# A change to a kernel

A Trainium2 kernel in raw Bass. Each change is traced through the code before it is run; then its result is given, and at the end why.

## The inputs

From the reference program:

~~~python
D_MODEL = 1024
BATCH = 1
SEQ = 256
DEPTH = 2
HEAD_DIM = 64
ROPE_THETA = 10000.0
EPS = 1e-6
SWA_WIDTH = D_MODEL // 2
SWA_Q_HEADS = SWA_WIDTH // HEAD_DIM
SWA_KV_HEADS = SWA_Q_HEADS // 4
SWA_GROUP = SWA_Q_HEADS // SWA_KV_HEADS
WINDOW = 128
BLOCK = 128
DIFF_V_DIM = 2 * HEAD_DIM
DIFF_WIDTH = D_MODEL - SWA_WIDTH
DIFF_HEADS = DIFF_WIDTH // DIFF_V_DIM
MIX_WIDTH = SWA_WIDTH + DIFF_WIDTH
COL_QA = SWA_Q_HEADS * HEAD_DIM
COL_KA = SWA_KV_HEADS * HEAD_DIM
COL_VA = SWA_KV_HEADS * HEAD_DIM
COL_QD = DIFF_HEADS * 2 * HEAD_DIM
COL_KD = DIFF_HEADS * 2 * HEAD_DIM
COL_VD = DIFF_HEADS * DIFF_V_DIM
IN_COLS = COL_QA + COL_KA + COL_VA + COL_QD + COL_KD + COL_VD
SPLITS = [COL_QA, COL_QA + COL_KA, COL_QA + COL_KA + COL_VA,
          COL_QA + COL_KA + COL_VA + COL_QD,
          COL_QA + COL_KA + COL_VA + COL_QD + COL_KD]
D_FF = 3584
N_EXPERTS = 8
TOP_K = 2
MOE_ROWS = 256
N_DENSE = (DEPTH + 1) // 2
N_MOE = DEPTH // 2
N_MOD = 6
def setup_inputs(seed: int = 0) -> dict:
    key = jax.random.key(seed)
    ks = jax.random.split(key, 24)
    f32 = jnp.float32
    nrm = lambda k, shape, s: jax.random.normal(k, shape, f32) * s
    D, F, E = D_MODEL, D_FF, N_EXPERTS
    return {
        "x": nrm(ks[0], (BATCH, SEQ, D), 1.0),
        "c": nrm(ks[1], (BATCH, D), 1.0),
        "positions": jnp.broadcast_to(jnp.arange(SEQ, dtype=jnp.int32)[None, :], (BATCH, SEQ)),
        "ada_w": nrm(ks[2], (DEPTH, D, N_MOD * D), D ** -0.5),
        "ada_b": nrm(ks[3], (DEPTH, N_MOD * D), 0.02),
        "norm_mix_g": 1.0 + nrm(ks[4], (DEPTH, D), 0.02),
        "norm_ffn_g": 1.0 + nrm(ks[5], (DEPTH, D), 0.02),
        "w_in": nrm(ks[6], (DEPTH, D, IN_COLS), D ** -0.5),
        "w_out": nrm(ks[7], (DEPTH, MIX_WIDTH, D), MIX_WIDTH ** -0.5),
        "sink": nrm(ks[8], (DEPTH, SWA_Q_HEADS), 0.5),
        "lam_q1": nrm(ks[9], (DEPTH, HEAD_DIM), 0.1),
        "lam_k1": nrm(ks[10], (DEPTH, HEAD_DIM), 0.1),
        "lam_q2": nrm(ks[11], (DEPTH, HEAD_DIM), 0.1),
        "lam_k2": nrm(ks[12], (DEPTH, HEAD_DIM), 0.1),
        "subln_g": 1.0 + nrm(ks[13], (DEPTH, DIFF_V_DIM), 0.02),
        "ffn_w_gate": nrm(ks[14], (N_DENSE, D, F), D ** -0.5),
        "ffn_w_up": nrm(ks[15], (N_DENSE, D, F), D ** -0.5),
        "ffn_w_down": nrm(ks[16], (N_DENSE, F, D), F ** -0.5),
        "router_w": nrm(ks[17], (N_MOE, D, E), D ** -0.5),
        "moe_w_gate": nrm(ks[18], (N_MOE, E, D, F), D ** -0.5),
        "moe_w_up": nrm(ks[19], (N_MOE, E, D, F), D ** -0.5),
        "moe_w_down": nrm(ks[20], (N_MOE, E, F, D), F ** -0.5),
        "final_g": 1.0 + nrm(ks[21], (D,), 0.02),
    }
def setup_inputs(seed=0):
    import zlib
    import numpy as np
    out = dict(_drawn_inputs(seed))
    spreads = {}
    factors = {'norm_mix_g': 2.72,
     'sink': 64.0,
     'lam_q1': 4.274,
     'lam_q2': 2.974,
     'subln_g': 3.343,
     'final_g': 7.581}
    for name, (base, spread) in spreads.items():
        noise = np.random.default_rng([zlib.crc32(name.encode()), seed]).standard_normal(out[name].shape)
        drawn = base * np.exp(spread * noise) if base else spread * noise
        out[name] = __import__('jax').numpy.asarray(drawn.astype(out[name].dtype))
    for name, factor in factors.items():
        out[name] = (out[name] * factor).astype(out[name].dtype)
    return out
~~~

## The kernel

This version passes the check below. Parts that the changes do not touch are left out, as marked.

~~~python
import collections
import math
from contextlib import ExitStack
import numpy as np
import concourse.bass as bass
from concourse import mybir
ALU = mybir.AluOpType
ACT = mybir.ActivationFunctionType
AX_X = mybir.AxisListType.X
F32 = mybir.dt.float32
F32R = mybir.dt.float32r
I32 = mybir.dt.int32
U32 = mybir.dt.uint32
P = 128
D = 1024
SEQ = 256
DEPTH = 2
NT = SEQ // P
# ... lines 19 to 21 left out
EPS = 1e-6
# ... lines 23 to 29 left out
HB = BLOCK // 2
# ... lines 31 to 42 left out
RING = 3
# ... lines 44 to 75 left out
HU = 256
# ... lines 77 to 133 left out
    queue, loads, before, plan = list(FIRST_USE), [0] * RAWS, [None] * RAWS, {}
# ... lines 135 to 139 left out
        before[b] = g
# ... lines 141 to 165 left out
LAST_BANK = (2, 3, 6, 7)
# ... lines 167 to 217 left out
def tiles_of(n):
    return (1, 0) if n == 2 * DEPTH else (0, 1)
class Count:
    def __init__(self, sem):
        self.sem, self.n = sem, 0
# ... lines 223 to 226 left out
def plan_ring():
# ... lines 228 to 232 left out
    def mixer(layer, at):
# ... lines 234 to 239 left out
        one, two = (last + 1) % RING, (last + 2) % RING
        for slot, (of, n) in zip((one, two) + SPARE + (one, two, last, SPARE[0]), ADA_LATER[layer]):
# ... lines 242 to 259 left out
def build(nc, x_in, c_in, positions, inv_freq, ada_w, ada_b, mix_g, ffn_g, w_in, w_out, sink,
# ... lines 261 to 263 left out
    with ExitStack() as ctx:
# ... lines 265 to 285 left out
        xn = place("xn", [P, NT, D], F32)
# ... lines 287 to 302 left out
        fing = place("fing", [P, D], F32)
# ... lines 304 to 311 left out
        lamv = place("lamv", [P, 4, DEPTH * HEAD], F32, at + 13312)
        subg = place("subg", [P, DEPTH, P], F32, at + 15360)
# ... lines 314 to 324 left out
        m_act = place("m_act", [P, 4, 512], F32, at)
# ... lines 326 to 331 left out
        before = place("before", [P, P], F32)
# ... lines 333 to 343 left out
        sinks = place("sinks", [P, DEPTH * N_WIN], F32)
        negsink = place("negsink", [P, DEPTH * N_WIN], F32)
        lams = place("lams", [P, 2, DEPTH], F32)
        lame = place("lame", [P, 2, DEPTH], F32)
        neglam = place("neglam", [P, DEPTH], F32)
        at_subgs = region(DEPTH * P * 4)
        subgs = place("subgs", [P, DEPTH, P], F32, at_subgs)
# ... lines 351 to 359 left out
        modc = place("modc", [P, DEPTH, 6, KD], F32)
        A = place("A", [P, DEPTH, 2, KD], F32)
        half_neg = place("half_neg", [P, 8], F32)
        ssq = place("ssq", [P, NT], F32)
        ms = place("ms", [P, NT], F32)
        rstd = place("rstd", [P, NT], F32)
# ... lines 366 to 433 left out
        ps = ctx.enter_context(nc.psum_tensor("ps", [P, 8, 512], F32))
        def sem(name):
            return ctx.enter_context(nc.semaphore(name))
        w_loaded = [sem(f"w_loaded{i}") for i in range(RING + 2)]
        rows_loaded, x_loaded = sem("rows_loaded"), sem("x_loaded")
        consts_loaded, late_loaded, steps_loaded = sem("consts_loaded"), sem("late_loaded"), sem("steps_loaded")
        bias_loaded, table_ready = sem("bias_loaded"), sem("table_ready")
        setup_done, vec_silu, vec_ps, vec_cols = sem("setup_done"), sem("vec_silu"), sem("vec_ps"), sem("vec_cols")
        arg_ready, sin_done, lam_dot, lam_exp = sem("arg_ready"), sem("sin_done"), sem("lam_dot"), sem("lam_exp")
        hi_done, lo_done, parts_used = sem("hi_done"), sem("lo_done"), sem("parts_used")
        half_loaded, lead_mod, lead_turned, lead_ps = (
            sem("half_loaded"), sem("lead_mod"), sem("lead_turned"), sem("lead_ps"))
        ada_summed, ada_rows = sem("ada_summed"), sem("ada_rows")
        ada_used, mod_ready, cols_ps, cols_ready = sem("ada_used"), sem("mod_ready"), sem("cols_ps"), sem("cols_ready")
        gate_mix, gate_ff = sem("gate_mix"), sem("gate_ff")
        sq_done, ms_done, rstd_done, xn_done = sem("sq_done"), sem("ms_done"), sem("rstd_done"), sem("xn_done")
        tr_ps, tr_copied, tr_hi, tr_lo = sem("tr_ps"), sem("tr_copied"), sem("tr_hi"), sem("tr_lo")
        proj_ps, rope_done = sem("proj_ps"), sem("rope_done")
        qkT_ps, qkT_even, qkT_odd = sem("qkT_ps"), sem("qkT_even"), sem("qkT_odd")
        s_ps, max_done, exp_done, probs_done = sem("s_ps"), sem("max_done"), sem("exp_done"), sem("probs_done")
        pt_ps, pt_done, o_ps, o_done = sem("pt_ps"), sem("pt_done"), sem("o_ps"), sem("o_done")
        dsq_done, dms_done, drstd_done, mix_done = sem("dsq_done"), sem("dms_done"), sem("drstd_done"), sem("mix_done")
        wo_ps, x_mixed = sem("wo_ps"), sem("x_mixed")
        gu_ps, silu_done, act_done = sem("gu_ps"), sem("silu_done"), sem("act_done")
        at_ps, at_hi, at_lo = sem("at_ps"), sem("at_hi"), sem("at_lo")
        x_ffn, tile_ps = sem("x_ffn"), sem("tile_ps")
        router_ready, shift_ps, logit_ps = sem("router_ready"), sem("shift_ps"), sem("logit_ps")
        logit_copied, logit_rows = sem("logit_copied"), sem("logit_rows")
        ffn_sq, xt_ps, xt_done = sem("ffn_sq"), sem("xt_ps"), sem("xt_done")
        first_gathered, first_rows = sem("first_gathered"), sem("first_rows")
        gap_ready, gap_exp, chosen_ready, pos_ps = (
            sem("gap_ready"), sem("gap_exp"), sem("chosen_ready"), sem("pos_ps"))
# ... lines 466 to 471 stand in the diff
        main = signals("m_", m_loaded)
        over = signals("o_", [sem(f"o_loaded{i}") for i in range(OVER_RING)])
        spread_ready, spread_ps, spread_done = sem("spread_ready"), sem("spread_ps"), sem("spread_done")
        pick_ready, summed, added, last_ps = sem("pick_ready"), sem("summed"), sem("added"), sem("last_ps")
        over_pick, over_summed, over_added = sem("over_pick"), sem("over_summed"), sem("over_added")
        over_marked = sem("over_marked")
        def bias_loads(layer, rounds):
            src = ada_b[layer].rearrange("(r g n) -> g r n", r=3, g=4)
            return [(modrow[32 * g:32 * g + 32, rounds, :], src[g][rounds].partition_broadcast(32))
                    for g in range(4)]
        row_loads = [
            (vecrows[0:KD, :], c_in[0].rearrange("(k p) -> k p", p=P)),
            (vecrows[KD:3 * KD, :], mix_g.rearrange("l (k p) -> (l k) p", p=P)),
            (vecrows[3 * KD:5 * KD, :], ffn_g.rearrange("l (k p) -> (l k) p", p=P)),
            (vecrows[5 * KD:VECS, :], ada_b[0, 0:2 * D].rearrange("(k p) -> k p", p=P)),
        ]
        step_loads = [
            (pos_i[:], positions[0].rearrange("(t p) -> p t", p=P)),
            (inv[:], inv_freq[0].partition_broadcast(P)),
        ]
        const_loads = [
            (sinks[:], sink.rearrange("l h -> (l h)").partition_broadcast(P)),
            (subg[:], subln_g.rearrange("l n -> (l n)").partition_broadcast(P)),
        ] + [(lamv[:, i, :], lam.rearrange("l n -> (l n)").partition_broadcast(P))
             for i, lam in enumerate((lam_q1, lam_k1, lam_q2, lam_k2))]
        CONSTS = 16 * len(const_loads)
        SETUP = 10
        ada_v = ada_w.rearrange("l (q k p) (r n) -> l r q p k n", k=2, p=P, r=3)
        ada_first = ada_w[0].rearrange("(k p) n -> p k n", p=P)
        in_v = w_in.rearrange("l (k p) n -> l p k n", p=P)
# ... lines 502 to 512 left out
        def unit_act(c, b, n):
            return m_actX[:, 0:COL[n]] if c == "X" else m_act[:, 2 * (c == "B") + b, 0:COL[n]]
# ... lines 515 to 566 left out
        def _(sp):
# ... lines 568 to 684 left out
                for kind, s, n, i in chunk_order()[:EARLY]:
                    first_free(CHUNK_PLAN[(kind, s, n, i)][1] // 2)
                    load_chunk(MainSlot(s), main, N_EXP - 1, kind, n, i)
            def experts():
                expert = {0: N_EXP - 1}
                for kind, s, n, i in chunk_order()[EARLY:]:
                    if (kind, s, n, i) == OVER_CHUNK:
                        overflow()
                    if s not in expert:
                        sp.wait_ge(table_ready, 1)
                        r = SLOT_RANK[s]
                        expert[s] = sp.value_load(table[0:1, 0, r:r + 1], min_val=0, max_val=N_EXP - 1)
                    g, b, _, prior = CHUNK_PLAN[(kind, s, n, i)]
                    if prior is None:
                        first_free(b // 2)
                    else:
                        sp.wait_ge(main.used, prior + 1)
                    load_chunk(MainSlot(s), main, expert[s], kind, n, i)
            for dst, src in row_loads:
                sp.dma_start(dst, src).then_inc(rows_loaded, 16)
            lead_ada(0)
            lead_ada(1)
            lead_columns_in(0, 0)
            lead_columns_in(0, 1)
            lead_ada(2)
            lead_columns_in(1, 0)
            lead_ada(3)
            lead_columns_in(1, 1)
            mixer(0)
            sp.wait_ge(ada_used, ADA_CHUNKS)
# ... lines 715 to 725 stand in the diff
            pool.memset(mask[:], 0.0).then_inc(setup_done, 1)
            pool.memset(ones[:], 1.0).then_inc(setup_done, 1)
            pool.memset(half_neg[:], -0.5).then_inc(setup_done, 1)
            pool.wait_ge(setup_done, 4)
            pool.affine_select(out=ident[:], in_=ident[:], compare_op=ALU.not_equal, fill=1.0, base=0,
                               pattern=[[-1, P]], channel_multiplier=1).then_inc(setup_done, 1)
            pool.affine_select(out=before[:], in_=ones[:], compare_op=ALU.is_gt, fill=0.0, base=0,
                               pattern=[[1, P]], channel_multiplier=-1).then_inc(setup_done, 1)
            pool.affine_select(out=mask[:, 0, P:], in_=mask[:, 0, P:], compare_op=ALU.is_ge, fill=MASKED,
                               base=0, pattern=[[-1, P]], channel_multiplier=1).then_inc(setup_done, 1)
            pool.affine_select(out=mask[:, 1, :P], in_=mask[:, 1, :P], compare_op=ALU.is_ge, fill=MASKED,
                               base=0, pattern=[[1, P]], channel_multiplier=-1).then_inc(setup_done, 1)
            for r in range(N_EXP):
                s = SLOT_RANK.index(r)
                pool.memset(by_rank[:, 0, r:r + 1], float(SLOT_CAP[s]))
                pool.memset(by_rank[:, 1, r:r + 1], float(SLOT_BASE[s]))
            pool.iota(iota_row[:], pattern=[[1, MOST]], base=0, channel_multiplier=0,
                      allow_small_or_imprecise_dtypes=True).then_inc(setup_done, 1)
            pool.affine_select(out=tri[:], in_=ones[:, 0:(N_EXP + 1) * N_EXP].rearrange("p (e n) -> p e n", n=N_EXP),
                               compare_op=ALU.is_gt, fill=0.0, base=0, pattern=[[1, N_EXP + 1], [-1, N_EXP]],
                               channel_multiplier=0).then_inc(setup_done, 1)
            def norm(n):
                for i, t in enumerate(tiles_of(n)):
                    pool.wait_ge(ms_done, NT * n + i + 1)
                    pool.tensor_tensor(rstd[:, t:t + 1], ms[:, t:t + 1], half_neg[:, 0:1], ALU.pow).then_inc(
                        rstd_done, 1)
            def spread_gate(layer, which):
                r, done = 1 + which, (gate_mix, gate_ff)[which]
                pool.wait_ge(mod_ready, 3 * layer + r + 1)
                for h in range(2):
                    g = 2 * which + h
                    for j in range(4):
                        pool.dma_start(gate[32 * j:32 * j + 32, which, 512 * h:512 * h + 512],
                                       modrow[32 * g:32 * g + 32, r, :]).then_inc(done, 16)
            for layer in range(DEPTH):
                norm(2 * layer)
                if layer == 0:
                    pool.wait_ge(cols_ready, 1)
                    for dst, src in const_loads:
                        pool.dma_start(dst, src).then_inc(consts_loaded, 16)
                spread_gate(layer, 0)
                for t in range(NT):
                    pool.wait_ge(dms_done, NT * layer + t + 1)
                    four = slice(N_DIFF * t, N_DIFF * t + N_DIFF)
                    pool.tensor_tensor(rstd_d[:, four], ms_d[:, four], half_neg[:, four],
# ... lines 771 to 777 stand in the diff
                act.dma_start(x[:, t, :], x_in[0, t * P:t * P + P, :]).then_inc(x_loaded, 16)
            for dst, src in step_loads:
                act.dma_start(dst, src, allow_slow_non_contiguous=True).then_inc(steps_loaded, 16)
            act.wait_ge(rows_loaded, 16 * len(row_loads))
            act.activation(vecrows[0:KD, :], vecrows[0:KD, :], ACT.Silu).then_inc(vec_silu, 1)
            def high(q, wslot, hslot, off, n, loaded, freed):
                act.wait_ge(w_loaded[wslot], loaded)
                if not isinstance(freed, int) or freed > 0:
                    act.wait_ge(parts_used, freed)
                act.activation(halves(hslot)[0][:, off:off + n], W[:, wslot, off:off + n],
                               ACT.Copy).then_inc(hi_done, 1)
            def straight(kind, layer, c):
                for q, wslot, hslot, off, n, freed in straight_parts(kind, layer, c):
                    high(q, wslot, hslot, off, n, plan[(kind, layer, c)][2], freed)
            def square(n, i):
                done, first, step = ((x_loaded, 16 * NT, 0), (x_mixed, 2, 2), (x_ffn, 2, 2))[n]
                t = tiles_of(n)[i]
                act.wait_ge(done, first + i * step)
                act.activation(xn[:, t, :], x[:, t, :], ACT.Square, accum_out=ssq[:, t:t + 1]).then_inc(sq_done, 1)
            def ffn_square(i):
                t, h = i // 2, i % 2
                cols = slice(512 * h, 512 * h + 512)
                act.wait_ge(x_mixed, 5 + i)
                act.activation(xn[:, t, cols], x[:, t, cols], ACT.Square, scale=D ** -0.5,
                               accum_out=ssq_half[:, t, h:h + 1]).then_inc(ffn_sq, 1)
            def copy_x(i):
                act.wait_ge(xt_ps, i + 1)
                act.activation(token_part(xT, i), ps[:, i, :].rearrange("p (k n) -> p k n", k=4),
                               ACT.Copy).then_inc(xt_done, 1)
            def copy_logits(t):
                act.wait_ge(logit_ps, t + 1)
                act.activation(lgT[:, t, :], ps[:, LOGIT_BANK[t], 0:P], ACT.Copy).then_inc(logit_copied, 1)
# ... lines 810 to 818 stand in the diff
                    src = turned_rows(n, i)
                else:
                    act.wait_ge(tr_copied, copied(n, i))
                    src = tmp_part(i)
                act.activation(token_part(hTh, i), src, ACT.Copy).then_inc(tr_hi, 1)
            def lead_turned_high(p):
                i = LEAD_UNITS[p]
                act.wait_ge(tr_copied, p + 1)
                act.activation(token_part(hTh, i), tmp_part(p), ACT.Copy).then_inc(tr_hi, 1)
            def lead_high(c, h):
                q, wslot, hslot, off, n, freed = list(straight_parts("in", 0, c))[h]
                act.wait_ge(half_loaded if h else w_loaded[2], 16 * c + 16)
                act.activation(halves(hslot)[0][:, off:off + n], W[:, wslot, off:off + n],
                               ACT.Copy).then_inc(hi_done, 1)
            def straight_part(kind, layer, c, h):
                q, wslot, hslot, off, n, freed = list(straight_parts(kind, layer, c))[h]
                high(q, wslot, hslot, off, n, plan[(kind, layer, c)][2], freed)
            def attention(layer):
                for m in range(0, QK_TILES // 2, 2):
                    act.wait_ge(qkT_ps, 7 * layer + m + 1)
                    act.activation(qkT[:, 2 * m:2 * m + 2, :], ps[:, 2, :].rearrange("p (m n) -> p m n", m=2),
                                   ACT.Copy).then_inc(qkT_even, 1)
                for j in range(PAIRS + 2):
                    if j in (5, 9):
                        t = j // 4 - 1
                        act.wait_ge(o_done, PAIRS * layer + 4 * t + 2)
                        for h in range(N_DIFF):
                            at = WIN_WIDTH + h * P
                            act.activation(qk[:, t, h * P:h * P + P], xn[:, t, at:at + P], ACT.Square,
                                           accum_out=ssq_d[:, N_DIFF * t + h:N_DIFF * t + h + 1]).then_inc(dsq_done, 1)
# ... lines 849 to 860 left out
                    if j < PAIRS:
                        u, q, par = PAIRS * layer + j, j % 4, j % 2
                        act.wait_ge(max_done, u + 1)
                        for n in range(4):
                            e = act.activation(E[:, par, n, :], score_rows(par)[:, n, :], ACT.Exp,
                                               bias=negm[:, q, n:n + 1], scale=SCALE, accum_out=sums[:, q, n:n + 1])
# ... lines 867 to 941 left out
            def modulated_rows(sig, count, at, n, banks):
                act.wait_ge(sig.gathered, count)
                for k in range(KD):
                    a = act.activation(hX[:, k, at:at + n], gathered_at(n, banks, k), ACT.Identity,
                                       bias=modc[:, 1, 3, k:k + 1], scale=A[:, 1, 1, k:k + 1])
# ... lines 947 to 949 left out
            def step(s, n):
# ... lines 951 to 960 left out
                if (s, n) == (LAST, NPH - 1):
                    act.wait_ge(added, 2 * TOGETHER + 2)
                    for i in range(2 * NT):
                        t, h = tiles_of(2 * DEPTH)[i // 2], i % 2
                        act.activation(ps[:, LAST_BANK[i], :], x[:, t, 512 * h:512 * h + 512],
# ... lines 966 to 978 left out
            def experts():
                act.wait_ge(gate_ff, 8 * 16 * DEPTH)
                for k in range(KD):
                    if k % 2 == 0:
                        act.wait_ge(first_gathered, k // 2 + 1)
                    a = act.activation(hX[:, k, 0:GROUP_CAP[0]], first_row(k), ACT.Identity,
                                       bias=modc[:, 1, 3, k:k + 1], scale=A[:, 1, 1, k:k + 1])
# ... lines 986 to 1003 left out
            for c in range(2, IN_CHUNKS):
                straight("in", 0, c)
                if c == 3:
                    for dst, src in bias_loads(0, slice(1, 3)):
# ... lines 1008 to 1012 left out
            act.dma_start(fing[:], final_g.partition_broadcast(P)).then_inc(late_loaded, 16)
            act.wait_ge(cols_ps, 1)
            act.wait_ge(bias_loaded, 64)
            for dst, src in bias_loads(1, slice(0, 1)):
# ... lines 1017 to 1026 left out
            high_part(FF_BASE[0], plan["dense"], 0, 2)
            act.wait_ge(cols_ps, 2)
            act.wait_ge(gate_mix, 8 * 16)
            act.wait_ge(gate_ff, 8 * 16)
            for dst, src in bias_loads(1, slice(1, 3)):
                act.dma_start(dst, src).then_inc(bias_loaded, 16)
            turned_high(2, 0)
            turned_high(2, 1)
            high_part(FF_BASE[0], plan["dense"], 0, 3)
            square(1, 1)
            dense()
            straight_part("in", 1, 1, 0)
            square(2, 1)
            straight_part("in", 1, 1, 1)
            turned_high(3, 2)
            turned_high(3, 3)
            for c in range(2, IN_CHUNKS):
                straight("in", 1, c)
            straight("out", 1, 0)
            attention(1)
            straight("out", 1, 1)
            turned_high(4, 2)
            turned_high(4, 3)
            for i in range(2 * NT):
                if i == 2 * NT - 1:
                    copy_logits(0)
                ffn_square(i)
                copy_x(i)
            copy_logits(1)
            act.wait_ge(gap_ready, 1)
            act.activation(edl[:], dlt[:], ACT.Exp).then_inc(gap_exp, 1)
# ... lines 1058 to 1063 stand in the diff
            def then(instruction):
                dve.wait_ge(dve_step, step.mark(instruction))
            def low(q, wslot, hslot, off, n):
                at = slice(off, off + n)
                hi, lo = halves(hslot)
                dve.wait_ge(hi_done, q + 1)
                dve.tensor_tensor(lo[:, at], W[:, wslot, at], hi[:, at].bitcast(F32),
                                  ALU.subtract).then_inc(lo_done, 1)
            def straight(kind, layer, c):
                for q, wslot, hslot, off, n, _ in straight_parts(kind, layer, c):
                    low(q, wslot, hslot, off, n)
            def low_of(kind, layer, c, h):
                low(*list(straight_parts(kind, layer, c))[h][:-1])
            def steps():
                dve.wait_ge(steps_loaded, 16 * len(step_loads))
                then(dve.tensor_copy(pos_f[:], pos_i[:]))
                for t in range(NT):
                    i = dve.tensor_scalar(ang[:, t, :], inv[:], pos_f[:, t:t + 1], None, ALU.mult)
                then(i)
                for which, quarter in ((0, 0.0), (1, 0.25)):
                    then(dve.tensor_scalar(turns[:], ang[:], 1.0 / (2 * math.pi), quarter, ALU.mult, ALU.add))
                    then(dve.tensor_scalar(turns[:], turns[:], ROUNDER, None, ALU.add))
                    then(dve.tensor_scalar(turns[:], turns[:], -ROUNDER, None, ALU.add))
                    src = ang[:]
                    for part in TWO_PI_PARTS:
                        then(dve.scalar_tensor_tensor(out=arg[:, which], in0=turns[:], scalar=-part, in1=src,
                                                      op0=ALU.mult, op1=ALU.add))
                        src = arg[:, which]
                    then(dve.tensor_scalar(arg[:, which], src, quarter * 2 * math.pi, None, ALU.add))
                    i = dve.tensor_scalar(arg[:, which], src, 3.1415925, -3.1415925, ALU.min, ALU.max)
                    if which:
# ... lines 1095 to 1097 left out
            def differences():
                dve.wait_ge(consts_loaded, CONSTS)
                for i in range(2):
                    then(dve.tensor_tensor(lamv[:, 2 * i, :], lamv[:, 2 * i, :], lamv[:, 2 * i + 1, :], ALU.mult))
                    last = dve.reduce_sum(lams[:, i, :], lamv[:, 2 * i, :].rearrange("p (l n) -> p l n", l=DEPTH), AX_X)
# ... lines 1103 to 1105 left out
                for layer in range(DEPTH):
# ... lines 1107 to 1125 left out
            def lead_round(n):
                rows, block, cols = lead_block(n)
# ... lines 1128 to 1134 left out
                at = slice(4 * s, 4 * s + 4)
                b = (5 + a) * KD + 4 * s
                i = dve.tensor_tensor(modc[:, 0, a, at], cols.rearrange("p (g x) -> p g x", x=32)[:, :, 0],
# ... lines 1138 to 1177 left out
            def mean_square(n, i):
                t = tiles_of(n)[i]
                dve.wait_ge(sq_done, NT * n + i + 1)
                dve.tensor_scalar(ms[:, t:t + 1], ssq[:, t:t + 1], 1.0 / D, EPS, ALU.mult, ALU.add).then_inc(ms_done, 1)
            def normal(n, i):
                t = tiles_of(n)[i]
                dve.wait_ge(rstd_done, NT * n + i + 1)
                dve.tensor_scalar(xn[:, t, :], x[:, t, :], rstd[:, t:t + 1], None, ALU.mult).then_inc(xn_done, 1)
# ... lines 1186 to 1201 left out
            def rope(layer, c, t):
# ... lines 1203 to 1214 left out
                for col, heads, tile in ROPE_GROUPS[c]:
# ... lines 1216 to 1227 left out
                    last = dve.tensor_tensor(qk[:, t, tile * P:tile * P + heads * HEAD],
                                             rope_a[:, 0:heads * HEAD], rope_b[:, 0:heads * HEAD], ALU.add)
                    if tile == 4:
                        for h in range(2):
                            at = (tile + 1) * P + (1 - h) * HEAD
                            last = dve.tensor_tensor(qk[:, t, at:at + HEAD], rope_a[:, h * HEAD:h * HEAD + HEAD],
# ... lines 1234 to 1272 left out
            def head_out(layer, j):
                u, q, m, t = PAIRS * layer + j, j % 4, pair(2 * j), j // 4
                dve.wait_ge(o_ps, 2 * u + 2)
                dst, src = xn[:, t, m * P:m * P + 2 * P], ps[:, j % 2, 0:2 * P]
# ... lines 1277 to 1284 left out
            def attention(layer):
# ... lines 1286 to 1289 left out
                for j in range(PAIRS + 3):
# ... lines 1291 to 1301 left out
                    if j in (5, 9):
                        t = j // 4 - 1
                        dve.wait_ge(dsq_done, N_DIFF * (NT * layer + t + 1))
                        four = slice(N_DIFF * t, N_DIFF * t + N_DIFF)
                        dve.tensor_scalar(ms_d[:, four], ssq_d[:, four], 1.0 / P, EPS, ALU.mult,
                                          ALU.add).then_inc(dms_done, 1)
                    if j in (6, 10):
                        t = j // 4 - 1
                        dve.wait_ge(drstd_done, NT * layer + t + 1)
                        for h in range(N_DIFF):
                            o = xn[:, t, WIN_WIDTH + h * P:WIN_WIDTH + h * P + P]
# ... lines 1313 to 1319 left out
            def mixed(layer, n):
# ... lines 1321 to 1325 left out
                cols = slice(512 * c, 512 * c + 512)
                then(dve.tensor_tensor(tmp_row[:, n % 2, :], ps[:, OUT_BANK[(c, t)], :], gate[:, 0, cols], ALU.mult))
                dve.tensor_tensor(x[:, t, cols], x[:, t, cols], tmp_row[:, n % 2, :], ALU.add).then_inc(x_mixed, 1)
# ... lines 1329 to 1491 left out
            def added_rows(e):
                for half, quarters in enumerate(ADD_QUARTERS):
                    dve.wait_ge(summed, 2 * e + half + 1)
                    for i, q in enumerate(quarters):
                        cols = slice(HU * q, HU * q + HU)
                        a = dve.tensor_tensor(x[:, :, cols], x[:, :, cols], ps[:, ADD_BANKS[e][2 * half + i], :].rearrange(
# ... lines 1498 to 1524 left out
            def over_shares(o):
# ... lines 1526 to 1534 left out
                for q in range(4):
                    cols = slice(HU * q, HU * q + HU)
                    a = dve.tensor_tensor(x[:, :, cols], x[:, :, cols], ps[:, q, :].rearrange("p (t n) -> p t n", t=NT),
# ... lines 1538 to 1544 left out
                        used = dve.value_load(table[0:1, 1, bass.ds(o, 1)], min_val=0, max_val=1)
                        with dve.If(used > 0):
                            z = OverSlot(o)
                            dve.wait_ge(main.gathered, GROUP_OF[OVER_AT[0]])
                            def half_picked(i):
                                i.then_inc(over_picked, 1)
                                dve.wait_ge(over_picked, o + 1)
                            picks(over_rel, OVER_CAP, half_picked).then_inc(over.pick, 1)
                            dve.wait_ge(over.pick, o + 1)
                            dve.tensor_scalar(over_rel[:], over_rel[:], -float(OVER_CAP), None, ALU.add).then_inc(over_less, 1)
                            dve.wait_ge(over_less, o * 2 + 1)
                            for n in range(NPH):
                                gated(over, z, n)
                            output_rows(over, z).then_inc(over.y, 1)
                            over_shares(o)
                            dve.wait_ge(over_marked, o * 16 + 16)
                            dve.memset(over_end[:], 0.0)
            def gates_of_rows():
                dve.wait_ge(gate_ff, 8 * 16 * DEPTH)
                for h in range(2):
                    rows = slice(HEAD * h, HEAD * h + HEAD)
                    dve.tensor_copy(gate2[rows, :], gate[rows, 1, 512 * h:512 * h + 512])
                for q in range(4):
                    rows = slice(32 * q, 32 * q + 32)
                    i = dve.tensor_copy(gateX[rows, :], gate[rows, 1, HU * q:HU * q + HU])
                then(i)
            def experts():
                rows_of_tokens()
                expert_table()
                for s, n in STEPS:
                    step_of(s, n)
# ... lines 1576 to 1596 stand in the diff
                    dve.wait_ge(tile_ps, 1)
                else:
                    dve.wait_ge(parts_used, FF_BASE[0] + NB * PARTS)
                for h in range(2):
                    cols = slice(512 * h, 512 * h + 512)
                    then(dve.tensor_tensor(tmp_row[:, h, :], ps[:, 2 * t + h, :], gate[:, 1, cols], ALU.mult))
                    dve.tensor_tensor(x[:, t, cols], x[:, t, cols], tmp_row[:, h, :], ALU.add).then_inc(x_ffn, 1)
            def ffn_mean(t):
                dve.wait_ge(ffn_sq, 2 * t + 2)
                dve.tensor_scalar(ms[:, t:t + 1], ssq_half[:, t, 1:2], ssq_half[:, t, 0:1], EPS,
                                  ALU.add, ALU.add).then_inc(ms_done, 1)
            def router():
                dve.wait_ge(late_loaded, 32)
                for to, by in ((rwA[:, :, 0:N_EXP], A[:, 1, 1, :]), (rwS[:], modc[:, 1, 3, :])):
                    i = dve.tensor_tensor(to, rw[:], by.unsqueeze(2).broadcast_to([P, KD, N_EXP]), ALU.mult)
                then(i)
                dve.reduce_sum(rw_shift[:], rwS[:].rearrange("p k e -> p e k"), AX_X).then_inc(router_ready, 1)
            def chosen_of(t):
                dve.wait_ge(logit_rows, t + 1)
                dve.wait_ge(rstd_done, NT * 3 + t + 1)
                then(dve.scalar_tensor_tensor(out=lg[:, t, :], in0=ps[:, LOGIT_BANK[t], 2 * P:2 * P + N_EXP], scalar=rstd[:, t:t + 1],
                                              in1=shift_logits[:], op0=ALU.mult, op1=ALU.add))
                then(dve.max(mv[:, t, :], lg[:, t, :]))
                then(dve.max_index(mi[:, t, :], mv[:, t, :], lg[:, t, :]))
                if t == 0:
                    ffn_mean(1)
                then(dve.tensor_copy(mf[:, t, :], mi[:, t, :]))
                if t:
                    dve.tensor_tensor(dlt[:], mv[:, :, 1], mv[:, :, 0], ALU.subtract).then_inc(gap_ready, 1)
                for r in range(2):
# ... lines 1627 to 1790 left out
            dve.wait_ge(gate_mix, 8 * 16 * DEPTH)
# ... lines 1792 to 1811 left out
        def _(pe):
# ... lines 1813 to 1828 left out
            def keep_wide(n, bank):
                for _ in range(n):
                    pe.matmul(ps[:, bank, :], ident[:], fing[:, 0:512], start=True, stop=True)
            def lead_chunk(n):
                s, a = LEAD[n]
                slot, _, loaded = plan[("ada", 0, n)]
                pe.wait_ge(w_loaded[slot], loaded)
                if s and a:
                    pe.wait_ge(tr_copied, 2)
                rows = lead_block(n)[0]
                for kk in range(KD):
                    for g in range(4):
                        at = kk * 512 + g * P
                        mm = pe.matmul(rows[32 * g:32 * g + 32, :], c_rep[:, kk, :], W[:, slot, at:at + P],
                                       start=(kk == 0), stop=(kk == KD - 1))
                mm.then_inc(ada_used, 1)
            def lead_columns(n):
                rows, block, cols = lead_block(n)
# ... lines 1847 to 1850 left out
                pe.transpose(cols, block, ident[:]).then_inc(cols_ps if n == 3 else lead_turned, 1)
            def lead_project(q, units):
# ... lines 1853 to 1856 left out
                for c, t in units:
                    pe.wait_ge(tr_lo, 2 * (q // 2) + t + 1)
                    tok, cols = slice(t * P, t * P + P), slice(512 * c, 512 * c + 512)
                    for kk in range(2):
                        k = 2 * q + kk
                        mm = three(ps[:, IN_ORDER.index((c, t)), :], hTh[:, k, tok], hTl[:, k, tok],
                                   hi[:, kk, cols], lo[:, kk, cols], k == 0, k == KD - 1)
# ... lines 1864 to 1873 left out
            def turn_rows_of(n, i):
                t, q = i // 2, i % 2
                pe.wait_ge(xn_done, {0: 0, 2: 2, 3: 4, 5: 6}[n] + t + 1) if n % 3 != 1 else None
                for kk in range(4):
                    at = (4 * q + kk) * P
                    mm = pe.transpose(turned_rows(n, i)[:, kk, :], xn[:, t, at:at + P], ident[:])
# ... lines 1880 to 1887 left out
            def project(kind, layer, c, t, ks=range(KD)):
# ... lines 1889 to 1897 left out
                tok = slice(t * P, t * P + P)
# ... lines 1899 to 1909 left out
            def attention(layer):
# ... lines 1911 to 1922 left out
                def scores_of(j):
# ... lines 1924 to 1926 left out
                    for e in range(2):
                        m = pair(2 * j + e)
                        for h in range(2):
# ... lines 1930 to 1933 left out
                            rows = slice(HEAD * h, HEAD * h + HEAD)
# ... lines 1935 to 1982 left out
            def gate_up(i, ks, b, is_first):
                half, t = i % 2, i // 2
                tok = slice(t * P, t * P + P)
                cols = slice(half * HB, half * HB + HB)
                for k in ks:
# ... lines 1988 to 1991 left out
                    mm = three(ps[:, 4 + i % 2, :].rearrange("p (g n) -> p g n", g=2), hTh[:, k, tok], hTl[:, k, tok],
                               hg_ff[0][:, k // 4, k % 4, :, cols], hg_ff[1][:, k // 4, k % 4, :, cols],
# ... lines 1994 to 2006 left out
            def down(i, ns, b, is_first, is_last=False):
# ... lines 2008 to 2013 left out
                for n in ns:
                    k = 2 * half + n
                    for h in range(2):
                        cols = slice(512 * h, 512 * h + 512)
                        mm = three(ps[:, 2 * t + h, :], aTh[:, i % 2, n, :], aTl[:, i % 2, n, :],
                                   hd_ff[0][:, k, cols], hd_ff[1][:, k, cols], is_first and k == 0, False)
# ... lines 2020 to 2023 left out
            def dense():
# ... lines 2025 to 2043 left out
                def one(b):
# ... lines 2045 to 2087 left out
                for b in range(1, NB - 1):
                    one(b)
# ... lines 2090 to 2100 left out
            def logits(t, half):
                tok = slice(t * P, t * P + P)
# ... lines 2103 to 2113 left out
            def positions_of(t):
                pe.wait_ge(chosen_ready, t + 1)
                at = [slice(i * N_EXP, i * N_EXP + N_EXP) for i in range(3)]
# ... lines 2117 to 2122 left out
            def first_gather(i):
                n = GROUP_CAP[0]
                if i == 0:
                    pe.wait_ge(xn_done, 2 * (DEPTH + 1) + 2)
                    pe.wait_ge(main.pick, 1)
                for k in (2 * i, 2 * i + 1):
                    for t in range(NT):
                        mm = pe.matmul(first_row(k), xn[:, t, k * P:k * P + P], pick[:, t, 0:n],
                                       start=(t == 0), stop=(t == NT - 1))
                mm.then_inc(first_gathered, 1)
            def gather(sig, count, n, banks):
                pe.wait_ge(sig.pick, count)
                for k in range(KD):
                    for t in range(NT):
                        mm = pe.matmul(gathered_at(n, banks, k), xn[:, t, k * P:k * P + P], pick[:, t, 0:n],
# ... lines 2138 to 2210 left out
            def rows_to_tokens(z, c, t, q, bank, start, stop):
                if c == "X":
                    rows = slice(32 * q, 32 * q + 32)
                    y = ysbX[rows, :]
                else:
                    rows = slice(HEAD * (q // 2), HEAD * (q // 2) + HEAD)
# ... lines 2217 to 2297 left out
                            unit_sums(over, z, "gate", 0)
                            unit_sums(over, z, "up", 0)
                            turn_units(over, z, 0)
                            unit_sums(over, z, "gate", 1)
                            down_sums(over, z, 0, range(0, 4))
                            unit_sums(over, z, "up", 1)
                            down_sums(over, z, 0, range(4, CHUNKS))
                            turn_units(over, z, 1)
                            down_sums(over, z, 1)
                            pe.wait_ge(over.y, o + 1)
                            pe.wait_ge(over_pick, o * 4 + 4)
                            for c in OVER_PASSES:
                                for t in range(NT):
                                    for q in (0, 2, 1, 3):
                                        mm = rows_to_tokens(z, c, t, q, q, c == "A" and t == 0, c == "B")
                            mm.then_inc(over_summed, 1)
                            pe.wait_ge(over_added, o + 1)
            def experts():
                first_gather(0)
                first_gather(1)
                for s, n in STEPS:
                    step(s, n)
                pe.wait_ge(pick_ready, TOGETHER + 2)
                pe.wait_ge(x_in_bank, 4)
                pe.wait_ge(y_last, 1)
                for i in range(4):
                    t, h = tiles_of(2 * DEPTH)[i // 2], i % 2
                    rows = slice(HEAD * h, HEAD * h + HEAD)
                    pe.matmul(ps[:, LAST_BANK[i], :], pickT["A"][rows, t, :], ysb[rows, 0, :],
                              start=False, stop=True, skip_group_check=True).then_inc(last_ps, 1)
            pe.wait_ge(setup_done, SETUP)
# ... lines 2329 to 2337 stand in the diff
            keep(18, 2)
            lead_project(0, IN_ORDER[0:3])
            lead_chunk(2)
            lead_project(0, IN_ORDER[3:4])
            lead_columns(2)
            lead_project(1, IN_ORDER[0:2])
            lead_chunk(3)
            lead_columns(3)
            lead_project(1, IN_ORDER[2:4])
            lead_project(2, IN_ORDER[0:4])
            lead_project(3, IN_ORDER[0:4])
            pe.wait_ge(cols_ready, 1)
            for c, t in IN_ORDER[4:]:
                project("in", 0, c, t)
            def mixed(layer):
                n = 3 * layer
                attention(layer)
                pe.wait_ge(mod_ready, 3 * layer + 3)
                project("out", layer, 0, 0)
                pe.wait_ge(mix_done, NT * N_DIFF * (layer + 1))
                pe.wait_ge(o_done, PAIRS * (layer + 1))
                turn_rows_of(n + 1, 2)
                turn_rows_of(n + 1, 3)
                project("out", layer, 1, 0)
                project("out", layer, 0, 1)
                if layer:
                    turn_x(0)
                    turn_x(1)
                pe.wait_ge(tr_lo, TURNS * (n + 1) + TURNS)
                mod_columns(2 * layer + 1)
                project("out", layer, 1, 1, range(0, 4))
# ... lines 2369 to 2419 left out
~~~

## The check

Each version is built for the chip and then run in the instruction-level simulator with its race detector on. The run must end, and the outputs must be finite and agree with the reference within bounds. A version can fail by a data race, a semaphore race, a deadlock, NaN or inf, wrong values, a read of memory that it has not written, or a refusal by the build. The simulator fills memory that was never written with NaN and refuses most reads of bytes that still belong to an earlier tile.

## Change 1, to the kernel above

~~~diff
--- before.py
+++ after.py
@@ -466,6 +466,7 @@
         dve_step, out_ready, out_written = sem("dve_step"), sem("out_ready"), sem("out_written")
         m_loaded = [sem(f"m_loaded{i}") for i in range(RAWS)]
         y_last, half_sq, x_in_bank = sem("y_last"), sem("half_sq"), sem("x_in_bank")
+        by_final, last_rstd, tile_ready = sem("by_final"), sem("last_rstd"), sem("tile_ready")
         def signals(name, loaded):
             return Signals(loaded, *(sem(name + what) for what in Signals._fields[1:]))
         over_less, over_picked = sem("over_less"), sem("over_picked")
@@ -715,11 +716,12 @@
             dense()
             mixer(1)
             experts()
-            for i in range(2 * NT):
-                t, cols = tiles_of(2 * DEPTH)[i // 2], slice(512 * (i % 2), 512 * (i % 2) + 512)
-                sp.wait_ge(out_ready, i + 1)
+            t = tiles_of(2 * DEPTH)[1]
+            for h in range(2):
+                cols = slice(512 * h, 512 * h + 512)
+                sp.wait_ge(out_ready, h + 1)
                 sp.dma_start(out[0, t * P:t * P + P, cols], xn[:, t, cols]).then_inc(out_written, 16)
-            sp.wait_ge(out_written, 16 * 2 * NT)
+            sp.wait_ge(out_written, 16 * 3)
         @block.gpsimd
         def _(pool):
             pool.memset(ident[:], 0.0).then_inc(setup_done, 1)
@@ -771,7 +773,10 @@
                                        ALU.pow).then_inc(drstd_done, 1)
                 spread_gate(layer, 1)
                 norm(2 * layer + 1)
-            norm(4)
+            for i in range(NT):
+                t = tiles_of(2 * DEPTH)[i]
+                pool.wait_ge(half_sq, i + 1)
+                pool.tensor_scalar(rstd[:, t:t + 1], ssq[:, t:t + 1], EPS, -0.5, ALU.add, ALU.pow).then_inc(last_rstd, 1)
         @block.scalar
         def _(act):
             for t in range(NT):
@@ -810,9 +815,16 @@
             def last_square(i):
                 t = tiles_of(2 * DEPTH)[i]
                 act.wait_ge(last_ps, 2 * i + 2)
-                act.activation(xn[:, t, :].rearrange("p (h n) -> p h n", h=2),
+                act.activation(m_act[:, 2 * i:2 * i + 2, :],
                                ps[:, LAST_BANK[2 * i]:LAST_BANK[2 * i] + 2, :], ACT.Square, scale=D ** -0.5,
                                accum_out=ssq[:, t:t + 1]).then_inc(half_sq, 1)
+            def first_out():
+                t = tiles_of(2 * DEPTH)[0]
+                act.wait_ge(by_final, 2)
+                act.wait_ge(last_rstd, 1)
+                act.activation(xn[:, t, :], xn[:, t, :], ACT.Identity, scale=rstd[:, t:t + 1]).then_inc(tile_ready, 1)
+                act.wait_ge(tile_ready, 1)
+                act.dma_start(out[0, t * P:t * P + P, :], xn[:, t, :]).then_inc(out_written, 16)
             def turned_high(n, i):
                 if n % 3 == 1:
                     act.wait_ge(tr_ps, TURNS * n + i + 1)
@@ -1058,6 +1070,7 @@
             experts()
             for i in range(NT):
                 last_square(i)
+            first_out()
         @block.vector
         def _(dve):
             step = Count(dve_step)
@@ -1576,21 +1589,21 @@
                 dve.wait_ge(main.used, MainSlot(LAST).used("down", NPH - 1, CHUNKS - 1))
                 dve.tensor_tensor(ysb[:, 0, :], ps[:, 5, :], gate2[:], ALU.mult).then_inc(y_last, 1)
             def last_slot():
-                last_mean(0)
                 for i in range(NT):
-                    t = tiles_of(2 * DEPTH)[i]
-                    dve.wait_ge(rstd_done, NT * 2 * DEPTH + i + 1)
                     for h in range(2):
-                        cols = slice(512 * h, 512 * h + 512)
-                        dve.scalar_tensor_tensor(out=xn[:, t, cols], in0=ps[:, LAST_BANK[2 * i + h], :],
-                                                 scalar=rstd[:, t:t + 1], in1=fing[:, cols], op0=ALU.mult,
-                                                 op1=ALU.mult).then_inc(out_ready, 1)
-                        if i == 0 and h == 0:
-                            last_mean(1)
-            def last_mean(i):
-                t = tiles_of(2 * DEPTH)[i]
-                dve.wait_ge(half_sq, i + 1)
-                dve.tensor_scalar(ms[:, t:t + 1], ssq[:, t:t + 1], EPS, None, ALU.add).then_inc(ms_done, 1)
+                        by_final_g(i, h)
+                dve.wait_ge(last_rstd, 2)
+                t = tiles_of(2 * DEPTH)[1]
+                for h in range(2):
+                    cols = slice(512 * h, 512 * h + 512)
+                    dve.wait_ge(by_final, 3 + h)
+                    dve.tensor_scalar(xn[:, t, cols], xn[:, t, cols], rstd[:, t:t + 1], None,
+                                      ALU.mult).then_inc(out_ready, 1)
+            def by_final_g(i, h):
+                t, cols = tiles_of(2 * DEPTH)[i], slice(512 * h, 512 * h + 512)
+                dve.wait_ge(last_ps, 2 * i + h + 1)
+                dve.tensor_tensor(xn[:, t, cols], ps[:, LAST_BANK[2 * i + h], :], fing[:, cols],
+                                  ALU.mult).then_inc(by_final, 1)
             def dense_out(t):
                 if t == 0:
                     dve.wait_ge(gate_ff, 8 * 16)
@@ -2329,9 +2342,9 @@
             pe.wait_ge(vec_silu, 1)
             pe.transpose(ps[:, 3, 0:VECS], vecrows[:], ident[0:VECS, 0:VECS]).then_inc(vec_ps, 1)
             pe.wait_ge(vec_cols, 1)
-            lead_chunk(0)
             for i in range(TURNS):
                 turn_rows_of(0, i)
+            lead_chunk(0)
             lead_columns(0)
             lead_chunk(1)
             lead_columns(1)
~~~

### Trace

**Step 1, the hunks.**
- Hunk 1 adds semaphores `by_final`, `last_rstd` and `tile_ready`.
- Hunk 2 (SP): two output DMAs remain, for tile `tiles_of(4)[1]`, and the final wait is 48.
- Hunk 3 (Pool): `norm(4)` becomes two `tensor_scalar` ops, `ssq` to `rstd`, signalling `last_rstd`.
- Hunk 4 (ACT): `last_square` writes `m_act[:, 2i:2i+2, :]` instead of `xn`. The new `first_out` scales `xn` in place and stores it.
- Hunk 5 calls `first_out`.
- Hunk 6 (DVE): `last_mean` goes. `by_final_g` reads PSUM banks `LAST_BANK` into `xn`, and two multiplies by `rstd` follow.
- Hunk 7 (PE): `lead_chunk(0)` moves after the four `turn_rows_of(0, i)`.

**Step 2, counts at the tail.** `tiles_of(4)` is `(1, 0)`.
- `last_ps` reaches 1, 2, 3, 4 for banks 2, 3, 6, 7.
- `last_square(0)` waits for 2 and `last_square(1)` for 4, giving `half_sq` 1 and 2.
- Pool waits for 1 and 2 and gives `last_rstd` 1 and 2.
- `by_final_g` waits for `last_ps` 1, 2, 3, 4 and gives `by_final` 1 to 4.
- `first_out` waits for `by_final` 2 and `last_rstd` 1. DVE then waits for `last_rstd` 2 and `by_final` 3 and 4.
- No wait in this chain depends on a later item of its own queue, so the tail does not deadlock. Each partial wait is fed by one engine's increments in queue order.

**Step 3, do the output DMAs have matching counts?** `first_out` adds 16 from ACT, and SP adds 16 for h=0 and 16 for h=1. The sum is 48, and `sp.wait_ge(out_written, 16 * 3)` asks for all of it. Two queues share the semaphore, but only the complete total is awaited, so the caution about partial fills does not apply. SP covers tile 0 in two halves and ACT covers tile 1 whole, so every output element is written once. Each DMA follows its producer through `out_ready` or `tile_ready`.

**Step 4, the removed blocks.** `norm(4)` waited for `ms_done` above NT*4, and `last_mean` produced those counts. Both go together. The DVE wait `rstd_done, NT * 2 * DEPTH + i + 1` goes too. The remaining printed waits on `rstd_done` reach NT*3+2 = 8, fed by norms 0 to 3. Nothing is left hanging.

**Step 5, is the arithmetic equal?** `Square` with scale `D ** -0.5` accumulates the mean of squares in `ssq[:, t]`. Pool forms `(ssq + EPS) ** -0.5`. Tile 1 becomes `(ps * fing) * rstd` on ACT and tile 0 the same on DVE. The old form was `(ps * rstd) * fing`, so only rounding differs. `scale=rstd[:, t:t + 1]` is a `[P, 1]` operand, which ACTIVATE accepts, and `Identity` is filler in every table set. The Pool op has SBUF operands only. The Trainium skill does not say whether Pool's `tensor_scalar` takes `pow`; the kernel already runs `ALU.pow` there through `tensor_tensor`, which is weaker evidence.

**Step 6, who still uses `xn` when `by_final_g` writes it?** PE gathers read `xn[:, t, k * P:k * P + P]`. They precede the last four matmuls in PE program order, and matmuls complete in order. `last_ps` 1 therefore proves those reads done. The first square no longer writes `xn`, so ACT and DVE do not collide there. `first_out` rewrites tile 1 after `by_final` 2, while DVE continues on tile 0.

**Step 7, who still uses `m_act`?** It is `[P, 4, 512]`. i=0 covers 0:2 and i=1 covers 2:4, and the source shape `[P, 2, 512]` matches. PE transposes of the last units precede `last_ps` in PE order and DVE's work on them precedes the transposes. The `act.wait_ge(last_ps, 2 * i + 2)` orders the overwrite. The lines placing other tensors over this region are left out; none of the printed tail reads one of them.

**Step 8, is `fing` present?** It is loaded with `late_loaded`, and `router()` on DVE waits `late_loaded, 32` long before. `fing` is then stable.

**Step 9, what orders the two readers of banks 2 and 3?** ACT reads `ps[:, LAST_BANK[2 * i]:LAST_BANK[2 * i] + 2, :]`. DVE reads `ps[:, LAST_BANK[2 * i + h], :]`. In the old code DVE came after `half_sq` through `last_mean`, Pool and `rstd_done`, so ACT's read had completed. Now DVE's only gate is `last_ps, 2 * i + h + 1`, and ACT's is `last_ps, 2 * i + 2`.

By hand for i=0:
- After matmul 0, DVE starts on bank 2, 512 columns at about one per cycle, more than 0.5 µs.
- Matmul 1 follows at once on PE and raises `last_ps` to 2 soon after.
- ACT then reads 1024 columns of banks 2 and 3, roughly 0.85 µs plus fixed cost, while DVE finishes bank 2 and proceeds to bank 3.

Both use all four quadrants. For i=1 the same holds on banks 6 and 7. Neither engine waits for the other: `by_final` is awaited by ACT only in `first_out`, after both squares, and `half_sq` reaches DVE only after all four `by_final_g`.

**Step 10, does a read against a read matter?** The Trainium skill's PSUM page states that two different engines on one bank and quadrant collide, ScalarE read with VectorE read included, and that colliding readers mostly get wrong data. The printed attention and logits code hands a bank from one engine to the next: `max_done` stands before the exponent's read of `score_rows`. The new tail breaks that discipline. Whether the simulator's detector counts two reads is the one uncertain point.

**Step 11, PE against the DVE reader.** While DVE reads bank 2, PE writes bank 3, then 6 and 7. These banks differ, so no PE conflict arises.

**Step 12, the moved `lead_chunk(0)`.** The turns wait for `xn_done` 1 and 2. `normal(0, i)` needs `rstd_done`, from `sq_done` and `x_loaded`, none of which needs `ada_used`. A cycle would arise only if DVE ran `lead_round(0)` before `normal(0, i)`, and that DVE order is left out. Bank sharing between `turned_rows(0, i)` and `lead_block(0)` is also left out. The guard `if s and a: pe.wait_ge(tr_copied, 2)` suggests that only a later block shares with the turned rows. Nothing printed shows a failure here.

**Step 13, weighing.** Counts, coverage, values and SBUF lifetimes close. The remaining fault is the unordered ACT and DVE reading of banks 2 and 3, and then 6 and 7, which overlaps in time on any plausible schedule. The forecast is a PSUM bank conflict reported as a data race. The doubt is a detector blind to pairs of reads, in which case the version would pass; a start-up deadlock from the move ranks far behind.

Verdict before the run: it fails with a data race (chance of passing: 42 in 100).

### Result

The version was refused by the build.

~~~text
AssertionError: tensor_scalar on nc.gpsimd: op0=add and op1=pow must each be one of bypass, add, subtract, mult, max, min, is_equal, is_gt, is_ge, is_le, is_lt, the Pool engine's TENSOR_SCALAR op set (neuron-cc: NCC_IXCG966 "Instruction engine check failed (Pool)"; a bit-vector op pair is a Vector-engine-only form there, NCC_IBIR766). not_equal and the bit-vector ops run on nc.vector.tensor_scalar; divide, pow, mod and abs_max on neither engine's tensor_scalar
  line 2430, in kernel: build(nc, *args, out)
  line 725, in build: @block.gpsimd
  line 779, in _: pool.tensor_scalar(rstd[:, t:t + 1], ssq[:, t:t + 1], EPS, -0.5, ALU.add, ALU.pow).then_inc(last_rstd, 1)
~~~

## Trying a fix

The build refuses `pool.tensor_scalar(..., EPS, -0.5, ALU.add, ALU.pow)` from hunk 3, which the message places at line 779: `add` is in the Pool engine's `TENSOR_SCALAR` op set, `pow` is not, and VectorE's `tensor_scalar` has none either. Step 5 left open whether the accepted `tensor_tensor` form proved this one, and it does not. A repair can form `ssq + EPS` with an allowed op and raise it with the accepted form, `tensor_tensor` against `half_neg`. Both fit on Pool, with `ms` as the free column between them, which keeps DVE out of the chain as the change intended. The second op reads the first one's output, so a wait must stand between them; `ms_done` stands at 8 after norms 0 to 3, so the new counts are 9 and 10. No other printed `pool.tensor_scalar` exists.

~~~diff
--- before.py
+++ after.py
@@ -777,5 +777,7 @@
                 t = tiles_of(2 * DEPTH)[i]
                 pool.wait_ge(half_sq, i + 1)
-                pool.tensor_scalar(rstd[:, t:t + 1], ssq[:, t:t + 1], EPS, -0.5, ALU.add, ALU.pow).then_inc(last_rstd, 1)
+                pool.tensor_scalar(ms[:, t:t + 1], ssq[:, t:t + 1], EPS, None, ALU.add).then_inc(ms_done, 1)
+                pool.wait_ge(ms_done, NT * 2 * DEPTH + i + 1)
+                pool.tensor_tensor(rstd[:, t:t + 1], ms[:, t:t + 1], half_neg[:, 0:1], ALU.pow).then_inc(last_rstd, 1)
         @block.scalar
         def _(act):
~~~

The `add` is in the listed set and the power repeats the form of `norm`. The waits for 9 and 10 are fed by Pool's own increments, after DVE's eight were awaited in `norm(3)`, so neither a deadlock nor a semaphore race should arise. The build stopped before any run, so step 9's unordered ACT and DVE reads of `LAST_BANK`, the `m_act` region and the moved `lead_chunk(0)` remain untested and carry most of the doubt. Chance of passing: 60 in 100.

The patched version failed with a data race.

~~~text
PsumBankConflict: PSUM bank conflict (core 0): Activation READ(ps) and the earlier DVE READ(ps) both use PSUM bank 2, partitions 0-31, and nothing orders them: the earlier instruction is DVE instruction #800 and engine Activation is only synchronized with DVE instructions through #799. Two engines may not access one 2048-byte PSUM bank within the same 32-partition quadrant at the same time, reads included and whether or not their bytes overlap (here partitions 0-127 on DVE and 0-127 on Activation): the bank is one single-ported RAM per partition and the hardware does not arbitrate. On trn2 the NEFF runs to completion and NRT reports TRAINIUM_NC_ERROR_TYPE_PSUM_COLLISION (NRT_EXEC_COMPLETED_WITH_ERR, code 1004), a colliding read can return corrupted data and a colliding Activation or DVE write is mostly dropped; measured for every pairing of a PE write, an Activation read or write and a DVE read or write in one block, clean across quadrants and across banks. Order the two with a semaphore wait, or put them on different banks. (neuron-cc's scheduler fences such pairs, in a pass concour
~~~

### A second try, on top of the first

The first try's fault is gone: the kernel builds, and a second fault it hid now shows, the one of step 9. ACT reads `ps` bank 2 while DVE instruction #800 reads it; ACT is synchronized with DVE only through #799. The reader on DVE is `by_final_g(0, 0)`, gated by `last_ps` 1; `last_square(0)` is gated by `last_ps` 2 alone. Both counts come from PE. Hunk 6 removed the old `last_mean` wait for `half_sq` that held DVE back. The same holds for bank 3, and for banks 6 and 7 at i=1. The repair must finish one reader per pair: `by_final` reaches `2 * i + 2` when both DVE reads of pair i are complete, so `last_square(i)` can await it. A DVE wait for `half_sq` would do too, but would delay each half's product until both halves are summed and squared.

~~~diff
--- before.py
+++ after.py
@@ -818,4 +818,5 @@
                 t = tiles_of(2 * DEPTH)[i]
                 act.wait_ge(last_ps, 2 * i + 2)
+                act.wait_ge(by_final, 2 * i + 2)
                 act.activation(m_act[:, 2 * i:2 * i + 2, :],
                                ps[:, LAST_BANK[2 * i]:LAST_BANK[2 * i] + 2, :], ACT.Square, scale=D ** -0.5,
~~~

ACT now reads banks 2 and 3 after `by_final` 2 and banks 6 and 7 after 4, while DVE's next pair lies in other banks. All four `by_final_g` need only `last_ps`, so DVE reaches its wait for `last_rstd` 2 with `by_final` at 4; no cycle forms. Increments 3 and 4 follow the counted ones on DVE. What remains is a third fault, in `m_act` or, less likely since the run came this far, the moved `lead_chunk(0)`. Chance of passing: 87 in 100.

The patched version passed the check.

The pass confirms both repairs together; the patched version was not run on a chip. The second try's "third fault" did not appear: the check found none in `m_act` or from the moved `lead_chunk(0)`. The patch cures both faults and keeps the direct PSUM reads and the split output. It gives up the overlap of ACT's square with DVE's products on the same pair of banks. In `first_out`, `act.wait_ge(by_final, 2)` now repeats what `last_square` awaited. Neither the move of `lead_chunk(0)` nor the `m_act` target was tested alone.

## Why change 1 failed

The rule that stops the build comes from the message alone: on Pool, each op of a `tensor_scalar` must belong to a listed set. Before the change, DVE added `EPS` and Pool's `norm` raised the sum by `tensor_tensor`, two accepted forms. The refusal comes while the program is built, so no instruction is simulated.

The second fault falls under the PSUM rule of the Trainium skill: two engines may not use one bank in one quadrant at once, and two reads count. The passing kernel kept it by a chain: ACT's square raised `half_sq`, DVE's `last_mean` awaited it, and `rstd_done` stood before DVE's own reads.

On a chip. The build refuses this version, so no program exists and nothing reaches a chip.

The trace in hindsight. Step 5 met the right line and left it undecided: "the kernel already runs `ALU.pow` there through `tensor_tensor`, which is weaker evidence". Legality in one instruction form was let stand for another. The printed code gave a warning: every `pow` printed in the passing kernel is a Pool `tensor_tensor` against `half_neg`, a tile memset to -0.5. That is a hint; the rule itself stands only in the message. Step 13 then dropped the open question from its ranking, although a refusal by the build comes before any race.

Steps 9 and 10 hold, and the first try's run settled what step 10 called uncertain: the check does count two reads. That fault could show only once the kernel was built, so the forecast named a real fault, but not the one that came first. In the patched version the wait for `by_final` in `last_square` places each square after both DVE reads of its pair.

To carry over. When a change gives an instruction an ALU op that the passing code does not use in that form on that engine, check each op against the set that the form accepts there. The same op in a `tensor_tensor` on the same engine proves nothing. When a change removes a step from a chain of waits, check also which accesses of different engines to one PSUM bank and quadrant that chain kept apart, two reads included.
